# A change to a kernel

A Trainium2 kernel in Tile. Each change is traced through the code before it is run; then its result is given, and at the end why.

## The inputs

From the reference program:

~~~python
D_MODEL = 1024
BATCH = 1
SEQ = 128
DEPTH = 2
DEC_BATCH = 1
DEC_SEQ = 512
PAST_LEN = 128
GRID_W = 64
N_DIRS = 2
D_A = D_MODEL // 4
RW_HEAD = 64
H_A = D_A // RW_HEAD
LORA_W = 64
LORA_A = 64
LORA_G = 128
D_B = D_MODEL // 2
DIFF_DH = 64
H_B = D_B // (2 * DIFF_DH)
D_C = D_MODEL // 4
HY_ORDER = 2
HY_DIRS = 2
HY_BANDS = 16
HY_EMB = 1 + 2 * HY_BANDS
HY_FFN = 64
HY_TARGET = 1e-2
HY_SHORT_PCT = 0.3
HY_LONG_PCT = 1.5
D_FF = 4 * D_MODEL
ROPE_BASE = 10000.0
Q_BLOCK = 128
RMS_EPS = 1e-6
GN_EPS = 64e-5
COL_SIZES = (3 * D_A, 2 * LORA_W, 2 * LORA_A, LORA_G, D_B, D_B, D_B, 3 * D_C)
IN_COLS = sum(COL_SIZES)
kernel_name = 'hybrid_rwkv7_diffattn_hyena_dit_step'
_first_inputs = setup_inputs
_narrow_inputs = setup_inputs
~~~

The reference program's inputs, by name, type and shape:

~~~text
x_prompt: float32 [1, 128, 1024]
x_sample: float32 [1, 512, 1024]
state_rwkv: float32 [1, 2, 2, 4, 64, 64]
cache_k: float32 [1, 2, 128, 4, 2, 64]
cache_v: float32 [1, 2, 128, 4, 128]
c: float32 [1, 1024]
c_ctx: float32 [1024]
w_mod: float32 [2, 1024, 6144]
b_mod: float32 [2, 6144]
g_mix_pre: float32 [2, 1024]
g_mix_post: float32 [2, 1024]
g_ffn_pre: float32 [2, 1024]
g_ffn_post: float32 [2, 1024]
w_in: float32 [2, 1024, 3456]
rwkv_conv: float32 [2, 3, 768]
rwkv_w0: float32 [2, 2, 256]
rwkv_w2: float32 [2, 2, 64, 256]
rwkv_a0: float32 [2, 2, 256]
rwkv_a2: float32 [2, 2, 64, 256]
rwkv_g2: float32 [2, 128, 256]
rwkv_kk: float32 [2, 256]
rwkv_ka: float32 [2, 256]
rwkv_rk: float32 [2, 4, 64]
rwkv_ln_w: float32 [2, 256]
rwkv_ln_b: float32 [2, 256]
diff_lq1: float32 [2, 64]
diff_lk1: float32 [2, 64]
diff_lq2: float32 [2, 64]
diff_lk2: float32 [2, 64]
diff_subln: float32 [2, 128]
hy_conv_w: float32 [2, 3, 768]
hy_conv_b: float32 [2, 768]
hy_w1: float32 [2, 33, 64]
hy_b1: float32 [2, 64]
hy_freq: float32 [2, 64]
hy_w2: float32 [2, 64, 64]
hy_b2: float32 [2, 64]
hy_w3: float32 [2, 64, 1024]
hy_decay: float32 [2, 256]
hy_bias: float32 [2, 2, 256]
w_out: float32 [2, 1024, 1024]
w_ff1: float32 [2, 1024, 4096]
w_ff2: float32 [2, 4096, 1024]
~~~

## The kernel

This version passes the check below. Parts that the changes do not touch are left out, as marked.

~~~python
import math
from contextlib import ExitStack
import numpy as np
import concourse.bass as bass
import concourse.tile as tile
from concourse import mybir
F32 = mybir.dt.float32
F32R = mybir.dt.float32r
F16 = mybir.dt.float16
AF = mybir.ActivationFunctionType
ALU = mybir.AluOpType
AX = mybir.AxisListType
PSUM = bass.MemoryType.PSUM
P = 128
NL = 2
TL = 512
TC = 128
T = TL + TC
NT = T // P
D = 1024
KD = D // P
CW = math.exp(-0.5)
MAGIC = 1.5 * 2.0 ** 23
TWO_PI_HI = 6.28125
TWO_PI_LO = 2.0 * math.pi - 6.28125
V_GMP, V_GFP, V_RCONV, V_W0, V_A0, V_KK, V_KA, V_RK, V_LNW, V_LNB = 0, 8, 16, 34, 38, 42, 44, 46, 48, 50
V_HCONV, V_HCB, V_HBIAS, V_SUBLN, V_B1, V_FREQ, V_B2 = 52, 70, 76, 80, 81, 82, 83
NV = 84
def _round12(x):
    m, e = np.frexp(np.asarray(x, np.float64))
    return np.ldexp(np.rint(m * 4096.0) / 4096.0, e)
def _hl(c):
    h = _round12(c)
    return h.astype(np.float32), _round12(c - h).astype(np.float32)
def _consts():
# ... lines 36 to 50 left out
    hs = (f[:, None] // 64 == np.arange(2)[None]).astype(f32)
# ... lines 52 to 64 left out
    cs = np.stack([np.tile(np.cos(ang), (2, 1)), np.tile(np.sin(ang) * sgn, (2, 1))], 1)
# ... lines 66 to 87 left out
    def pack(ms):
        out = []
        for m in ms:
            h, l = _hl(m)
            for q in (h, l):
                out.append(q.reshape(-1, P, q.shape[1]).transpose(1, 0, 2).reshape(P, -1))
        return np.ascontiguousarray(np.stack(out, 1).reshape(P, -1))
# ... lines 95 to 99 left out
class Net:
    def __init__(self, ctx, tc, I, O, dbg=None, nl=NL):
        self.ctx, self.tc, self.nc, self.I, self.O = ctx, tc, tc.nc, I, O
        self.dbg = dbg or {}
        self.nl = nl
        self.n = 0
        self.rr = 0
    def psum(self, c, **kw):
        for nm, n in kw.items():
            self.n += 1
            setattr(self, nm, c.enter_context(self.tc.tile_pool(name=f"{nm}_{self.n}", bufs=n, space=PSUM,
                                                                reuse_waits="tile")))
    def sb(self, c, name, bufs, side=None):
        self.n += 1
        kw = {} if side is None else {"side": side}
        return c.enter_context(self.tc.tile_pool(name=f"{name}_{self.n}", bufs=bufs, reuse_waits="tile", **kw))
    def t(self, pool, shape, dt=F32, tag=None, nm=None, bufs=None):
        self.n += 1
        nm = nm or tag
        kw = {} if bufs is None else {"bufs": bufs}
        return pool.tile(shape, dt, name=f"{nm}_{self.n}", tag=tag, **kw)
    def split(self, h, l, src, he="v", le="v"):
        self.copy(he, h, src)
        eng = {"v": self.nc.vector, "g": self.nc.gpsimd}[le]
        eng.tensor_tensor(out=l, in0=src, in1=h.bitcast(F32), op=ALU.subtract)
    def copy(self, e, out, in_):
        if e == "a":
            self.nc.scalar.copy(out, in_)
        elif e == "v":
            self.nc.vector.tensor_copy(out, in_)
        else:
            self.nc.gpsimd.tensor_copy(out, in_)
    def pairA(self, dt, nm):
        x = self.t(self.pA, [P, 2, T], dt, "A", nm)
        return x[:, 0], x[:, 1]
    def pb2(self, nm="b2"):
        return self.t(self.b2, [P, 2, 512], F32, "b2", nm)
    def phz(self, nm="hz"):
        return self.t(self.hz, [P, 2, 512], F32, "hz", nm)
    def pb1(self, nm="b1"):
        return self.t(self.b1, [P, 512], F32, "b1", nm)
    def pc1(self, nm="c1"):
        return self.t(self.c1, [P, 512], F32, "c1", nm)
    def mm3(self, out, a, b, first, last):
        nc = self.nc
        nc.tensor.matmul(out, a[0], b[0], start=first, stop=False)
        nc.tensor.matmul(out, a[0], b[1], start=False, stop=False)
        nc.tensor.matmul(out, a[1], b[0], start=False, stop=last)
    def load_w(self, src, pool=None):
        nc = self.nc
        r = self.t(self.pwr, [P, 1024], F32, "wr")
        nc.sync.dma_start(r, src)
        if pool is None:
            h = self.t(self.pwh, [P, 1024], F32R, "wh")
            l = self.t(self.pwl, [P, 1024], F32R, "wl")
        else:
            h, l = (self.t(pool, [P, 1024], F32R, tg, bufs=4) for tg in ("sh", "sl"))
        self.rr += 1
        self.split(h, l, r, he="a" if self.rr % 2 else "v", le="g" if self.rr % 3 == 0 else "v")
        return h, l
    def col(self, i, n=1, p0=0, p1=P):
        return self.vec[p0:p1, i:i + n]
    def setup(self):
        nc, tc, ctx, I = self.nc, self.tc, self.ctx, self.I
        ep = lambda *a, **k: ctx.enter_context(tc.tile_pool(*a, **k))
# ... lines 165 to 167 left out
        self.pA = ep(name="A", bufs=8)
# ... lines 169 to 171 left out
        def cload(name, shape, dt=F32):
            x = self.t(pc, shape, dt, name)
            (nc.sync if dt == F32 else nc.gpsimd).dma_start(x, I["k_" + name])
            return x
# ... lines 176 to 197 left out
        nc, I = self.nc, self.I
# ... lines 199 to 225 left out
        nc, I = self.nc, self.I
        ps = self.t(self.pm, [P, 512], F32, self.pmtag, "psmod")
# ... lines 228 to 248 left out
    def mt(self, pool, nm):
        return self.t(pool, [P, T], F32, "S", nm)[:, :512]
    def mod_cols(self, rows, js):
        ps = self.t(self.pm, [P, 512], F32, self.pmtag, "pscol")
        for a, j in enumerate(js):
            for q in range(4):
                o = (a * 4 + q) * 2
                self.nc.tensor.matmul(ps[:, o:o + 2], rows[:, q * P:(q + 1) * P], self.i2[:, j], start=True, stop=True)
        return ps[:, :16].rearrange("p (k c) -> p k c", c=2)
    def mod_scale(self, ps, gi, nm, vec):
        g = self.t(self.pl, [P, KD, 2], F32, nm)
        self.nc.vector.scalar_tensor_tensor(out=g, in0=ps, scalar=1.0,
                                            in1=vec[:, gi:gi + 8].unsqueeze(2).to_broadcast([P, KD, 2]),
                                            op0=ALU.add, op1=ALU.mult)
        return g
    def mod_shift(self, ps, nm):
        s = self.t(self.pl, [P, KD, 2], F32, nm)
        self.nc.vector.tensor_copy(s, ps)
        return s
    def mod_rows(self, rows, js):
        d = self.t(self.pd, [2, 1024], F32, f"grow{self.n}")
        for a, j in enumerate(js):
            self.nc.sync.dma_start(d[:, a * 512:a * 512 + 512], rows[32 * j:32 * j + 2])
        return d
    def mod_gate(self, d, pool):
        out = []
        for c in range(2):
            g = self.t(pool, [P, 1024], F32, f"gate{c}", bufs=1)
            self.nc.sync.dma_start(g, d[c:c + 1].partition_broadcast(P))
            out.append(g.rearrange("p (a b) -> p a b", a=2))
        return out
    def mods(self, l, pool):
        rs = []
        yield from self.mod_group(l, 0, pool, rs)
        self.S1 = self.mod_shift(self.mod_cols(rs[0], (0, 1)), "S1")
        self.G1 = self.mod_scale(self.mod_cols(rs[0], (2, 3)), V_GMP, "G1", self.vecs[l])
        yield
    def mods_late(self, l, pool, out):
        rs = []
        yield from self.mod_group(l, 1, pool, rs)
        d1 = self.mod_rows(rs[0], (0, 1))
        S2 = self.mod_shift(self.mod_cols(rs[0], (2, 3)), "S2")
        yield
        yield from self.mod_group(l, 2, pool, rs)
        G2 = self.mod_scale(self.mod_cols(rs[1], (0, 1)), V_GFP, "G2", self.vecs[l])
        d2 = self.mod_rows(rs[1], (2, 3))
        out += [d1, S2, G2, d2]
        yield
        if l + 1 < self.nl:
            yield from self.mods(l + 1, pool)
    def rstd(self, pool, ss, n, eps, shape, nm="rstd"):
        r = self.t(pool, shape, F32, nm + "m")
        self.nc.gpsimd.tensor_scalar(out=r, in0=ss, scalar1=1.0 / n, scalar2=eps, op0=ALU.mult, op1=ALU.add)
        o = self.t(pool, shape, F32, nm)
        self.nc.gpsimd.tensor_tensor(out=o, in0=r, in1=self.mhalf[:shape[0]].to_broadcast(shape), op=ALU.pow)
        return o
    def denseA(self, src, act, apart=False):
        h, l = self.load_w(src)
        ps = self.pb2("psA")
        def mm(k, i, a, b, hf):
            self.nc.tensor.matmul(ps[:, hf, :320], (h, l)[a][:, k * P:(k + 1) * P],
                                  act[b][k][:, hf * 320:hf * 320 + 320],
                                  start=k == 0 and i == 0, stop=k == KD - 1 and i == 2)
# ... lines 312 to 323 left out
    def denseB(self, pss, srcs, act, order=None):
        n = len(srcs)
        order = order or range(n)
        for q, i in enumerate(order):
            w = self.load_w(srcs[i])
            for j in range(NT):
                self.pairs(pss[j], w, act, i, j, q == 0, q == n - 1)
    def pairs(self, ps, w, act, i, j, first, last):
        for kk in range(2):
            k = 2 * i + kk
            a = (act[0][k][:, j * P:(j + 1) * P], act[1][k][:, j * P:(j + 1) * P])
            b = (w[0][:, kk * 512:kk * 512 + 512], w[1][:, kk * 512:kk * 512 + 512])
            self.mm3(ps, a, b, first and kk == 0, last and kk == 1)
    def five(self):
        x, y = self.pb2("psB"), self.pb2("psB")
        return [x[:, 0], x[:, 1], y[:, 0], y[:, 1], self.pc1("psB1")]
    def dense_apart(self, srcs, act, pool):
        ws = [self.load_w(s, pool) for s in srcs]
        n = len(srcs)
        for j in range(NT):
            ps = self.pb1("psD") if j % 2 else self.pc1("psD")
            for i in range(n):
                self.pairs(ps, ws[i], act, i, j, i == 0, i == n - 1)
            yield j, ps
    def conv(self, u, w0, step, out, bias=None):
        nc = self.nc
        wm, wc, wp = (self.col(w0 + j * step) for j in range(3))
        if bias is None:
            nc.scalar.activation(out, u, AF.Copy, scale=wc)
        else:
            nc.scalar.activation(out, u, AF.Identity, scale=wc, bias=bias)
        for a, b in ((0, TL), (TL, T)):
            nc.vector.scalar_tensor_tensor(out=out[:, a + 1:b], in0=u[:, a:b - 1], scalar=wm, in1=out[:, a + 1:b],
                                           op0=ALU.mult, op1=ALU.add)
            nc.vector.scalar_tensor_tensor(out=out[:, a:b - 1], in0=u[:, a + 1:b], scalar=wp, in1=out[:, a:b - 1],
                                           op0=ALU.mult, op1=ALU.add)
    def h2(self, x):
        return x.rearrange("p (h n) -> p h n", h=2)
    def mm640(self, lhsT, rhs, parts=P):
        ps = self.phz("ps640")
        pairs = lhsT if isinstance(lhsT, list) else [(lhsT, rhs)]
        for hf in range(2):
            for i, (a, b) in enumerate(pairs):
                self.nc.tensor.matmul(ps[:parts, hf, :320], a, b[:, hf * 320:hf * 320 + 320],
                                      start=i == 0, stop=i == len(pairs) - 1)
        return ps[:parts, :, :320]
    def headscale(self, pool, sq, n, eps, fn):
        nc = self.nc
        ps = self.pb1("pshs")
        for j in range(NT):
            nc.tensor.matmul(ps[:, 2 * j:2 * j + 2], sq[:, j * P:(j + 1) * P], self.hsum, start=True, stop=True)
        m = self.t(pool, [P, 2 * NT], F32, "hsm")
        nc.vector.tensor_scalar(out=m, in0=ps[:, :2 * NT], scalar1=1.0 / n, scalar2=eps, op0=ALU.mult, op1=ALU.add)
        r = self.t(pool, [P, 2 * NT], F32, "hsr")
        nc.gpsimd.tensor_tensor(out=r, in0=m, in1=self.mhalf.to_broadcast([P, 2 * NT]), op=ALU.pow)
        rb = sq
        nc.vector.tensor_copy(rb.rearrange("p (j f) -> p j f", f=64), r.unsqueeze(2).to_broadcast([P, 2 * NT, 64]))
        yield
        for a, b in ((0, 384), (384, T)):
            ps = self.pb1("pshb")
            for j in range(a, b, P):
                nc.tensor.matmul(ps[:, j - a:j - a + P], rb[:, j:j + P], self.ident, start=True, stop=True)
            fn(slice(a, b), ps[:, :b - a])
            yield
    def attention(self, l, pool, fill):
        rope = self.t(self.pA, [P, 2, T], F32, "A", "rope")[:, :, :TL]
        self.nc.sync.dma_start(rope, self.I["k_rope"].rearrange("p (a b) -> p a b", a=2))
        heads, units = {}, []
        heads[0] = self.at_head(l, 0, rope, pool)
        stages = (self.at_scores, self.at_values, self.at_out)
        todo = [(h, j) for h in range(4) for j in range(NT)]
        for n in range(len(todo) + 2):
            if n < len(todo):
                h, j = todo[n]
                if j == 2 and h < 3:
                    heads[h + 1] = self.at_head(l, h + 1, rope, pool)
                units.append({"j": j, "h": h, "head": heads[h]})
            for k, f in enumerate(stages):
                if 0 <= n - k < len(todo):
                    f(units[n - k], pool)
            if n >= 16:
                next(fill, None)
    def at_head(self, l, h, rope, pool):
        nc, I = self.nc, self.I
        rot = [(i + 16) % 32 for i in range(32)]
        hs = slice(h * P, (h + 1) * P)
        kk = self.t(self.pA, [P, 2, T], F32, "A", "kk")
        uk, kr = kk[:, 0], kk[:, 1]
        uq = self.t(pool, [P, T], F32, "ql", bufs=1)
        nc.sync.dma_start(uk, self.Qd[4 + h])
        nc.sync.dma_start(uq, self.Qd[h])
        nc.sync.dma_start(kr[:, TL:], I["cache_kT"][l, h])
        vt = self.t(pool, [P, NT + 1, P], F32, "vt")
        nc.sync.dma_start(vt[:, :NT], self.Vd[:, :, hs])
        nc.sync.dma_start(vt[:, NT], I["cache_v"][l][:, hs])
        qp = self.t(self.pA, [P, 2, T], F32, "A", "qp")
        nc.gpsimd.memset(qp[64:, 0], 0.0)
        nc.gpsimd.memset(qp[:64, 1], 0.0)
        for src, isq in ((uk, 0), (uq, 1)):
            sh = self.t(pool, [P, TL], F32, "rsh", bufs=1)
            nc.vector.stream_shuffle(sh, src[:, :TL], rot)
            s2 = sh
            nc.gpsimd.tensor_tensor(out=s2, in0=sh, in1=rope[:, 1], op=ALU.mult)
            cs = self.t(pool, [P, TL], F32, "rcs", bufs=1)
            nc.vector.tensor_tensor(out=cs, in0=src[:, :TL], in1=rope[:, 0], op=ALU.mult)
            if isq:
                for m in range(2):
                    r = slice(64 * m, 64 * m + 64)
                    nc.vector.tensor_tensor(out=qp[r, m, :TL], in0=cs[r], in1=s2[r], op=ALU.add)
                    nc.scalar.copy(qp[r, m, TL:], src[r, TL:])
            else:
                nc.vector.tensor_tensor(out=kr[:, :TL], in0=cs, in1=s2, op=ALU.add)
        yb = self.t(pool, [P, T], F32, "yb", bufs=1)
        return {"uk": uk, "kr": kr, "qp": qp, "vt": vt, "yb": yb}
    def at_scores(self, u, pool):
        nc, H, j = self.nc, u["head"], u["j"]
        lat = j < 4
        nk = u["nk"] = T if lat else TC
        pm = []
        s = self.t(pool, [P, 2], F32, "asum")
        for m in range(2):
            q = H["qp"][:, m, j * P:(j + 1) * P]
            ps = self.t(self.pss, [P, 1024], F32, "pss")
            if lat:
                nc.tensor.matmul(ps[:, :TL], q, H["kr"][:, :TL], start=True, stop=True)
                nc.tensor.matmul(ps[:, TL:T], q, H["kr"][:, TL:], start=True, stop=True)
            else:
                nc.tensor.matmul(ps[:, :TC], q, H["uk"][:, TL:], start=True, stop=True)
            mn = self.t(pool, [P, 1], F32, "amin")
            nc.vector.tensor_reduce(out=mn, in_=ps[:, :nk], axis=AX.X, op=ALU.min)
            pe = self.t((self.pwh, self.pwl)[m], [P, 1024], F32, ("wh", "wl")[m], "pexp")[:, :T]
            nc.scalar.activation(pe[:, :nk], ps[:, :nk], AF.Exp, bias=mn, scale=-1.0, accum_out=s[:, m:m + 1])
            pm.append(pe)
        rc = self.t(pool, [P, 1], F32, "arec")
        nc.vector.reciprocal(rc, s[:, 1:2])
        cf = self.t(pool, [P, 1], F32, "acf")
        nc.vector.scalar_tensor_tensor(out=cf, in0=s[:, 0:1], scalar=rc, in1=self.nlam, op0=ALU.mult, op1=ALU.mult)
        e0 = u["e0"] = self.t(pool, [P, 1], F32, "ae0", bufs=4)
        nc.gpsimd.tensor_tensor(out=e0, in0=s[:, 0:1], in1=s[:, 0:1], op=ALU.mult)
        w = u["w"] = pm[0]
        nc.vector.scalar_tensor_tensor(out=w[:, :nk], in0=pm[1][:, :nk], scalar=cf, in1=w[:, :nk],
                                       op0=ALU.mult, op1=ALU.add)
    def at_values(self, u, pool):
        nc, w, nk, j = self.nc, u["w"], u["nk"], u["j"]
        wt = self.t(self.pwr, [P, 1024], F32, "wr", "awt")[:, :T]
        for i0 in range(0, nk, TL):
            w_ = min(TL, nk - i0)
            pst = self.pb1("pst")
            for i in range(w_ // P):
                nc.tensor.transpose(pst[:, i * P:(i + 1) * P], w[:, i0 + i * P:i0 + (i + 1) * P], self.ident)
            self.copy("a" if i0 or j % 2 else "v", wt[:, i0:i0 + w_], pst[:, :w_])
        pso = self.t(self.pso, [P, 512], F32, "pso")[:, :P]
        for i in range(nk // P):
            v = u["head"]["vt"][:, (i if i < 4 else NT) if j < 4 else 4]
            nc.tensor.matmul(pso, wt[:, i * P:(i + 1) * P], v, start=i == 0, stop=i == nk // P - 1)
        o = u["o"] = self.t(pool, [P, P], F32, "ao")
        nc.scalar.copy(o, pso)
    def at_out(self, u, pool):
        nc, o, j, yb = self.nc, u["o"], u["j"], u["head"]["yb"]
        on = self.t(pool, [P, P], F32, "aon")
        ss = self.t(pool, [P, 1], F32, "ass")
        nc.scalar.activation(on, o, AF.Square, accum_out=ss)
# ... lines 486 to 491 left out
        nc.tensor.transpose(psy, on, self.ident)
        nc.scalar.activation(yb[:, j * P:(j + 1) * P], psy, AF.Copy, scale=self.slw)
        if j == NT - 1:
            nc.sync.dma_start(self.Yd[2 + u["h"]], yb)
    def emit_mix(self, pool, tmp, mix, k):
        y = self.t(tmp, [P, T], F32, "ym")
        self.nc.sync.dma_start(y, self.Yd[k])
        x = self.t(pool, [P, 2, T], F32R, "M", bufs=8)
        self.split(x[:, 0], x[:, 1], y, "a", "g" if k % 3 == 2 else "v")
        mix[0][k], mix[1][k] = x[:, 0], x[:, 1]
        if "mix" in self.dbg:
            self.nc.sync.dma_start(self.dbg["mix"][k], y)
    @staticmethod
    def weave(*gens, back=None):
        gens = list(gens)
        while gens:
            for g in list(gens):
                try:
                    next(g)
                except StopIteration:
                    gens.remove(g)
            if back is not None:
                next(back, None)
    @staticmethod
    def mesh(*gens):
        gens = list(gens)
        while gens:
            for g in list(gens):
                try:
                    next(g)
                    yield
                except StopIteration:
                    gens.remove(g)
    @staticmethod
    def chain(*gens):
        for g in gens:
            yield from g
    def rw_operands(self, l, ur, pool, tmp):
        nc, I = self.nc, self.I
        pk, prw = pool
        ptmp, psm = tmp
        w2, a2 = (self.t(psm, [P, 256], F32, nm, bufs=1) for nm in ("w2", "a2"))
        g2 = self.t(prw, [P, 256], F32, "g2", bufs=1)
        for x, nm in ((w2, "w2"), (a2, "a2"), (g2, "g2")):
            nc.sync.dma_start(x, I[nm][l])
        smask = self.t(psm, [P, 2, NT, P], F16, "smask", bufs=1)
        nc.gpsimd.memset(smask, 1.0)
        nc.gpsimd.memset(smask[:, 0, :, 0:1], 0.0)
        nc.gpsimd.memset(smask[:, 1, :, P - 1:P], 0.0)
        self.npair = 0
        uw, ua, ug0 = ur[6:9]
        ug = self.t(pk, [P, T], F32, "ug", bufs=1)
        nc.scalar.activation(uw, uw, AF.Tanh)
        nc.scalar.activation(ug, ug0, AF.Tanh, scale=0.5)
        nc.vector.tensor_scalar(out=ug, in0=ug, scalar1=0.5, scalar2=0.5, op0=ALU.mult, op1=ALU.add)
        S = lambda nm: self.t(ptmp, [P, T], F32, "S", nm)
        self.rw = [{"ug": ug, "g2": g2} for _ in range(2)]
        def pair(nm):
            self.npair += 1
            if self.npair > 10:
                return self.t(self.pA, [P, 2, T], F32, "A", nm)
            return self.t(self.pA2, [P, 2, T], F32, "A2", nm)
        def start(p):
            w = self.rw[p]
            r, k, v = (ur[2 * i + p] for i in range(3))
            s = S("ksq")
            nc.scalar.activation(s, k, AF.Square, scale=self.col(V_KK + p))
            kk = S("kk")
            vt = self.t(pk, [P, T], F32, "vt")
            w.update(r=r, k=k, v=v, kk=kk, kds=self.t(pk, [P, T], F32, "bon"),
                     vt=vt.rearrange("p (j t) -> p j t", j=NT), s=[None] * 2, done=set())
            yield from self.headscale(psm, s, 0.25, 4e-12, lambda sl, bc: nc.vector.scalar_tensor_tensor(
                out=kk[:, sl], in0=k[:, sl], scalar=self.col(V_KK + p), in1=bc, op0=ALU.mult, op1=ALU.mult))
            yield from self.tokmajor(vt, v)
        def prep(p):
            return [self.rw_prep(l, p, d, self.rw[p], uw, ua, w2, a2, smask, S, pair, prw, psm) for d in range(2)]
        def tail(p):
            w = self.rw[p]
            for d in range(2):
                tok = pair("tok")
                w["s"][d]["tok"] = tok.rearrange("p q (j t) -> p q j t", j=NT)
                for q in range(2):
                    yield from self.tokmajor(tok[:, q], w["s"][d]["BK"][:, q].rearrange("p j t -> p (j t)"))
            kds = w["bon"] = w["kds"]
            nc.vector.scalar_tensor_tensor(out=kds, in0=w["r"], scalar=self.col(V_RK + p), in1=kds,
                                           op0=ALU.mult, op1=ALU.mult)
            yield from self.each640([(self.bones, kds)], lambda sl, ps: nc.vector.tensor_tensor(
                out=kds[:, sl], in0=w["v"][:, sl], in1=ps, op=ALU.mult))
        yield from self.mesh(start(0), start(1))
        yield from self.mesh(*prep(0))
        yield from self.mesh(tail(0), *prep(1))
        yield from tail(1)
    def rw_begin(self, pool, pG):
        nc = self.nc
        self.bp = [self.t(pool, [P, 2, 2, P], F32, f"bp{i}", bufs=1) for i in range(2)]
        for x in self.bp:
            nc.gpsimd.memset(x, 0.0)
        self.nbp = self.ng = 0
        def groups(p):
            ss = self.rw[p]["s"]
            g = [{"ent": [(ss[d], j) for j in ss[d]["order"][a:a + 2]]} for a in (0, 2) for d in range(2)]
            return g + [{"ent": [(ss[0], 4), (ss[1], 4)]}]
        self.gs = [groups(0), groups(1)]
        self.inv = [self.rw_inverse(G, pG, pool, i) for i, G in enumerate(self.gs[0] + self.gs[1])]
        for g in self.inv[:2]:
            for _ in range(2):
                next(g)
                yield
    def rw_scan(self, l, pool, pG, fin, back):
        nc = self.nc
        def one_dir(p, Gs, d):
            for G, idx in ((Gs[d], (0, 1)), (Gs[2 + d], (0, 1)), (Gs[4], (d,))):
                while "tf" not in G:
                    yield
                yield from self.rw_states(l, p, G, idx, w_[p]["vt"], w_[p]["y5"], w_[p]["done"], pool)
            ready[p] += 1
        def finish_when(p):
            while ready[p] < 2:
                yield
            yield from finish(p)
        def inv_at(g, tick):
            for _ in range(tick):
                yield
            yield from g
        def finish(p):
            w = self.rw[p]
            yacc, bon = w["yacc"], w["bon"]
            yc = self.t(fin, [P, T], F32, "yc", bufs=1)
            yield from self.each640([(self.bones, yacc)], lambda sl, ps: nc.vector.scalar_tensor_tensor(
                out=yc[:, sl], in0=ps, scalar=-1.0 / 64, in1=yacc[:, sl], op0=ALU.mult, op1=ALU.add))
            s = yacc
            nc.scalar.activation(s, yc, AF.Square)
            yield from self.headscale(pool, s, 64.0, 64e-5, lambda sl, bc: nc.vector.scalar_tensor_tensor(
                out=yc[:, sl], in0=yc[:, sl], scalar=self.col(V_LNW + p), in1=bc, op0=ALU.mult, op1=ALU.mult))
            nc.vector.scalar_tensor_tensor(out=yc, in0=yc, scalar=self.col(V_LNB + p), in1=bon,
                                           op0=ALU.add, op1=ALU.add)
            yield from self.each640([(w["g2"][:, p * P:(p + 1) * P], w["ug"])], lambda sl, ps: nc.vector.tensor_tensor(
                out=yc[:, sl], in0=yc[:, sl], in1=ps, op=ALU.mult))
            nc.sync.dma_start(self.Yd[p], yc)
        w_, ready = self.rw, [0, 0]
        for p in range(2):
            w_[p]["yacc"] = self.t(fin, [P, T], F32, "yacc")
            w_[p]["y5"] = w_[p]["yacc"].rearrange("p (j t) -> p j t", j=NT)
        gs = self.gs
        actors = [one_dir(p, gs[p], d) for p in range(2) for d in range(2)]
        actors += [inv_at(g, max(4 * i - 2, 0)) for i, g in enumerate(self.inv)]
        self.weave(*actors, finish_when(0), finish_when(1), back=back)
        for _ in back:
            pass
    def each640(self, pairs, fn):
        for hf in range(2):
            sl = slice(hf * 320, hf * 320 + 320)
            ps = self.pb1("ps640")[:, :320]
            for i, (a, b) in enumerate(pairs):
                self.nc.tensor.matmul(ps, a, b[:, sl], start=i == 0, stop=i == len(pairs) - 1)
            fn(sl, ps)
            yield
    def rw_prep(self, l, p, d, w, tw, ua, w2, a2, smask, S, pair, pool, psm):
        nc, I = self.nc, self.I
        r, k, kk, kds = w["r"], w["k"], w["kk"], w["kds"]
        fs = slice(p * P, (p + 1) * P)
        v5 = lambda x: x.rearrange("p (j t) -> p j t", j=NT)
        ds_ = slice(64 * d, 64 * d + 64)
        sw, aa = S("sw"), S("aa")
        nc.scalar.activation(self.h2(sw), self.mm640(w2[ds_, fs], tw[ds_]), AF.Tanh, scale=0.5,
                             bias=self.hb[:, 2 * d + p:2 * d + p + 1])
        yield
        nc.vector.tensor_scalar(out=sw, in0=sw, scalar1=0.5, scalar2=0.5, op0=ALU.mult, op1=ALU.add)
        nc.scalar.activation(self.h2(aa), self.mm640(a2[ds_, fs], ua[ds_]), AF.Tanh, scale=0.5,
                             bias=self.hb[:, 4 + 2 * d + p:5 + 2 * d + p])
        yield
        L = S("L")
        sm = smask[:, d].rearrange("p j t -> p (j t)")
        rev = slice(None) if d == 0 else slice(None, None, -1)
        nc.vector.tensor_tensor_scan(out=L[:, rev], data0=sm[:, rev], data1=sw[:, rev], initial=0.0,
                                     op0=ALU.mult, op1=ALU.add)
        mid, end = (63, 127) if d == 0 else (64, 0)
        yield
        pmid = self.t(pool, [P, NT], F32, "pmid", bufs=4)
        nc.scalar.activation(pmid, v5(L)[:, :, mid], AF.Exp, scale=-CW)
        lm = self.t(psm, [P, NT], F32, "lmid")
        nc.vector.tensor_copy(lm, v5(L)[:, :, mid])
        Lc = L
# ... lines 675 to 677 left out
        ZR = pair("ZR")
        Z, R = ZR[:, 0], ZR[:, 1]
        nc.scalar.activation(R, Lc, AF.Exp, scale=-CW)
        pend = self.t(pool, [P, NT], F32, "pend", bufs=4)
        nc.vector.tensor_copy(pend, v5(R)[:, :, end])
        nc.scalar.activation(Z, sw, AF.Exp, scale=-CW)
        pi = L
        nc.scalar.activation(pi, Lc, AF.Exp, scale=CW)
        nc.vector.scalar_tensor_tensor(out=Z, in0=Z, scalar=-2.0, in1=kk, op0=ALU.mult, op1=ALU.mult)
        nc.gpsimd.tensor_tensor(out=R, in0=R, in1=r, op=ALU.mult)
        yield
        BK = pair("BK")
        nc.vector.scalar_tensor_tensor(out=BK[:, 0], in0=aa, scalar=1.0, in1=kk, op0=ALU.add, op1=ALU.mult)
        nc.vector.tensor_tensor(out=BK[:, 0], in0=BK[:, 0], in1=pi, op=ALU.mult)
        nc.vector.tensor_scalar(out=aa, in0=aa, scalar1=self.hka[:, p:p + 1], scalar2=self.omka[:, p:p + 1],
# ... lines 693 to 703 left out
        s0 = self.t(psm, [P, 64], F32, "s0")
# ... lines 705 to 710 left out
        w["s"][d] = {"d": d, "order": order, "ZR": q4(ZR), "Z": v5(Z), "R": v5(R), "BK": q4(BK), "st": st, "cur": 0,
                "pmid": pmid, "pend": pend}
    def tokmajor(self, out, src):
        for a, b in ((0, 384), (384, T)):
            ps = self.pb1("pstr")
            for j in range(a, b, P):
                self.nc.tensor.transpose(ps[:, j - a:j - a + P], src[:, j:j + P], self.ident)
            self.nc.scalar.copy(out[:, a:b], ps[:, :b - a])
            yield
    def bank4(self, pool, tag):
        return self.t(pool, [P, 512], F32, tag).rearrange("p (u t) -> p u t", u=4)
    def rw_inverse(self, G, pG, pool, ci):
# ... lines 723 to 726 left out
        us = range(4)
# ... lines 728 to 749 left out
        H = lambda nm, bufs, dt=F16: self.t(pG, [P, 4, P], dt, nm, bufs=bufs)
# ... lines 751 to 759 left out
        ps = self.bank4(self.px, "px")
# ... lines 761 to 784 left out
        ps = self.bank4(self.px, "px")
# ... lines 786 to 789 left out
        ps = self.bank4(self.px, "px")
# ... lines 791 to 795 left out
    def rw_states(self, l, p, G, idx, vt, yacc, done, pool):
        nc, O = self.nc, self.O
        gb, gk, tf = G["gb"], G["gk"], G["tf"]
        for i in idx:
# ... lines 800 to 810 left out
            X = self.t(pool, [P, P], F32, "sX")
# ... lines 812 to 816 left out
            SA = self.t(pool, [P, P], F32, "sA")
# ... lines 818 to 854 left out
    def sinp(self, pool, out, x, shape):
        nc = self.nc
        q = self.t(pool, shape, F32, "hs", "hq")
        nc.vector.tensor_scalar(out=q, in0=x, scalar1=1.0 / (2.0 * math.pi), scalar2=MAGIC, op0=ALU.mult, op1=ALU.add)
        nc.vector.tensor_scalar(out=q, in0=q, scalar1=-MAGIC, scalar2=None, op0=ALU.add)
        nc.vector.scalar_tensor_tensor(out=x, in0=q, scalar=-TWO_PI_HI, in1=x, op0=ALU.mult, op1=ALU.add)
        nc.vector.scalar_tensor_tensor(out=x, in0=q, scalar=-TWO_PI_LO, in1=x, op0=ALU.mult, op1=ALU.add)
        nc.vector.tensor_scalar(out=x, in0=x, scalar1=3.14159250, scalar2=-3.14159250, op0=ALU.min, op1=ALU.max)
        nc.scalar.activation(out, x, AF.Sin)
    def hyena_filters(self, l, tp):
        nc, I = self.nc, self.I
# ... lines 866 to 954 left out
        nc.gpsimd.tensor_scalar(out=nrm[:, 4:], in0=nrm[:, 4:], scalar1=1.0 / 128, scalar2=None, op0=ALU.mult)
    def cload(self, pool, shape, src, tag, bufs):
        x = self.t(pool, shape, F32R, tag, bufs=bufs)
        self.nc.gpsimd.dma_start(x, src)
        return x
    def hyena_consts(self, pool):
        f = [self.cload(pool, [P, 1024], self.I["k_dftf"][:, i * 1024:(i + 1) * 1024], f"dftf{i}", 1) for i in range(4)]
        f = [x.rearrange("p (q k c) -> p q k c", q=2, k=2) for x in f]
        self.dftf = {(par, cs): f[2 * par + cs] for par in range(2) for cs in range(2)}
        c = self.cload(pool, [P, 1024], self.I["k_dftc"], "dftc", 1)
        self.dftc = c.rearrange("p (s q c) -> p s q c", s=4, q=2)
    def dft_piece(self, pool, src, par, cs):
        i = par * 2 + cs
        x = self.cload(pool, [P, 1024], self.I[src][:, i * 1024:(i + 1) * 1024], "dft", 4)
        return x.rearrange("p (q k c) -> p q k c", q=2, k=2)
    def long_conv(self, l, o, z, gate, pool, last=False):
        nc = self.nc
        nrm = self.nrm[l]
        H = lambda dt, nm: self.t(pool, [P, 512], dt, "H", nm, bufs=13)
        c2 = lambda x: x.rearrange("p (a c) -> p a c", c=256)
        F = []
        for cs in range(2):
# ... lines 977 to 995 left out
        Z = []
        for cs in range(2):
# ... lines 998 to 1013 left out
        ps = self.pb1("psz")
        for cs in range(2):
# ... lines 1016 to 1018 left out
        def cmul(zr, zi, fr, fi, w):
            t1, t2, t3 = (c2(H(F32, "cm"))[:, :w] for _ in range(3))
            nc.vector.tensor_tensor(out=t1, in0=zr, in1=fr, op=ALU.mult)
            nc.gpsimd.tensor_tensor(out=t2, in0=zi, in1=fi, op=ALU.mult)
            nc.vector.tensor_tensor(out=t1, in0=t1, in1=t2, op=ALU.subtract)
            nc.vector.tensor_tensor(out=t3, in0=zr, in1=fi, op=ALU.mult)
            nc.gpsimd.tensor_tensor(out=zi, in0=zi, in1=fr, op=ALU.mult)
            nc.vector.tensor_tensor(out=t3, in0=t3, in1=zi, op=ALU.add)
            return t1, t3
# ... lines 1028 to 1071 left out
    def hyena(self, l, x, pool):
        c = self.cload(pool, [P, 1024], self.I["k_dftc"], "dftc", 1)
        self.dftc = c.rearrange("p (s q c) -> p s q c", s=4, q=2)
        z1 = self.long_conv(l, 0, x[4:6], x[0:2], pool)
        z2 = self.long_conv(l, 1, z1, x[2:4], pool, True)
        for ct in range(2):
            self.nc.sync.dma_start(self.Yd[6 + ct], z2[ct])
# ... lines 1079 to 1092 left out
    def norm_tok(self, x, out, pool):
        nc = self.nc
        ss = self.t(pool, [P, 1], F32, "ss")
        nc.scalar.activation(out, x, AF.Square, accum_out=ss)
        r = self.rstd(pool, ss, D, 1e-6, [P, 1])
        nc.vector.tensor_scalar(out=out, in0=x, scalar1=r, scalar2=None, op0=ALU.mult)
    def act_tiles(self):
        x = [self.t(self.pA, [P, 2, T], F32R, "A", f"act{k}") for k in range(KD)]
        return [y[:, 0] for y in x], [y[:, 1] for y in x]
    def norm_feat(self, xn, j0, j1, G, S, act, pool):
# ... lines 1103 to 1105 left out
        for k in range(KD):
# ... lines 1107 to 1111 left out
            m = min(b, TL) - a
            nc.scalar.activation(y[:, :m], ps[:, :m], AF.Identity, scale=G[:, k, 0:1], bias=S[:, k, 0:1])
            if b > TL:
                nc.vector.tensor_scalar(out=y[:, m:w], in0=ps[:, m:w], scalar1=G[:, k, 1:2], scalar2=S[:, k, 1:2],
                                        op0=ALU.mult, op1=ALU.add)
            self.split(act[0][k][:, a:b], act[1][k][:, a:b], y[:, :w], "a" if k % 2 else "v", "g" if k % 4 == 0 else "v")
    def prologue(self, xsrc):
        nc = self.nc
        with ExitStack() as c:
            self.psum(c, b2=2, hz=1)
            ph = self.sb(c, "hf", 2, "right")
            pn = self.sb(c, "n", 2)
            px = self.sb(c, "nx", 5)
            self.pm, self.pmtag = self.b2, "b2"
            self.small(0)
# ... lines 1127 to 1131 left out
            for _ in mods:
                pass
            act = self.act_tiles()
            xn = []
            for j in range(NT):
# ... lines 1137 to 1139 left out
                self.norm_tok(x, y, pn)
                xn.append(y)
                if j == 2:
                    self.norm_feat(xn, 0, 3, self.G1, self.S1, act, pn)
# ... lines 1144 to 1147 left out
        return act
    def column(self, l, i, act, out, apart=False, scale=1.0):
        ps = self.denseA(self.I["w_in"][l, i], act, apart)
        self.nc.scalar.activation(self.h2(out), ps, AF.Copy, scale=scale)
        if "u" in self.dbg:
            self.nc.sync.dma_start(self.dbg["u"][i], out)
    def hyena_rwkv_columns(self, l, act, pR, ph):
        hx = []
        for i in range(6):
            u = self.t(ph, [P, T], F32, "uhr", bufs=2)
            self.column(l, 17 + i, act, u, i < 2)
            x = self.t(ph, [P, T], F32, f"hx{i}")
            self.conv(u, V_HCONV + i, 6, x, bias=self.col(V_HCB + i))
            hx.append(x)
        self.hyena(l, hx, ph)
        ur = [None] * 9
        for i in (6, 7, 8, 0, 2, 4, 1, 3, 5):
            x = self.t(pR, [P, T], F32, "S", f"u{i}")
            if i < 6:
                u = self.t(ph, [P, T], F32, "uhr", bufs=2)
                self.column(l, 8 + i, act, u)
                self.conv(u, V_RCONV + i, 6, x)
            else:
                self.column(l, 8 + i, act, x)
            ur[i] = x
        return ur
    def qkv_columns(self, l, act, pool):
        nc, I, O = self.nc, self.I, self.O
        for i in range(8):
            u = self.t(pool, [P, T], F32, "us")
            self.column(l, i, act, u, scale=-0.125 if i < 4 else 1.0)
            nc.sync.dma_start(self.Qd[i], u)
            if i >= 4:
                nc.sync.dma_start(O["ck"][l, i - 4], u[:, TL:])
        x, y = self.pb2("psB"), self.pb2("psB")
        pss = [x[:, 0], x[:, 1], y[:, 0], y[:, 1], self.phz("psB1")[:, 0]]
        self.denseB(pss, [I["w_v"][l, i] for i in range(4)], act)
        for j in range(NT):
            v = self.t(pool, [P, 512], F32, "vs")
            self.copy("v" if j % 2 else "a", v, pss[j])
            nc.sync.dma_start(self.Vd[:, j], v)
            if j == 4:
                nc.sync.dma_start(O["cv"][l], v)
    def layer(self, l, act, xsrc, xdst):
        nc, tc, I, O = self.nc, self.tc, self.I, self.O
        self.vec = self.vecs[l]
        last = l == self.nl - 1
        self.nlam, self.slw, self.omka, self.hb, self.hka = self.sm[l]
        dram = lambda nm, shape: self.t(self.pd, shape, F32, f"{nm}{l}")
        self.Yd = [dram(f"mix{i}_", [P, T]) for i in range(KD)]
        self.Qd = [dram(f"qk{i}_", [P, T]) for i in range(8)]
        x1d = dram("x1_", [NT, P, D])
        self.Vd = dram("v_", [P, NT, 512])
        late = []
        cR, c = ExitStack(), ExitStack()
        pR = self.sb(cR, "ur", 9, "right")
        with ExitStack() as c1:
            self.psum(c1, b2=2, hz=1)
            with ExitStack() as ch:
                ur = self.hyena_rwkv_columns(l, act, pR, self.sb(ch, "hy", 1))
            prw = self.sb(c, "rw", 2)
            pk = self.sb(c, "rk", 2)
            self.pA2 = self.sb(c, "ra", 10)
            ptmp, psm = self.sb(cR, "rt", 9, "right"), self.sb(cR, "rv", 2, "right")
            with ExitStack() as cq:
                pq = self.sb(cq, "qkv", 2)
                for _ in self.rw_operands(l, ur, (pk, prw), (ptmp, psm)):
                    pass
                self.qkv_columns(l, act, pq)
        cR.close()
        with ExitStack() as ca:
            self.psum(ca, pss=2, pst=1, pso=1)
            prs, prg = self.sb(c, "rs", 2, "right"), self.sb(c, "rg", 2, "right")
            self.attention(l, self.sb(ca, "at", 2), self.rw_begin(prs, prg))
        with c:
            self.psum(c, px=3, pq=2, pm=1)
            self.pmtag = "pm"
            pfin = self.sb(c, "rf", 2)
            pM = self.sb(c, "rm", 2)
            self.rw_scan(l, prs, prg, pfin, self.mods_late(l, pM, late))
        d1, S2, G2, d2 = late
        with ExitStack() as c0:
            self.psum(c0, b2=2, c1=2)
            pacc = self.sb(c0, "acc", 1)
            acc = [self.t(pacc, [P, D], F32, f"acc{j}") for j in range(NT)]
            with ExitStack() as c:
                pM = self.sb(c, "M", 1)
                px = self.sb(c, "x", 3)
                pm = self.sb(c, "nm", 2)
                pw = self.sb(c, "w4", 4)
                gate = self.mod_gate(d1, px)
                mix = [[None] * KD, [None] * KD]
                for k in (2, 3, 4, 5, 6, 7, 0, 1):
                    self.emit_mix(pM, pm, mix, k)
                pss = self.five()
                self.denseB(pss, [I["w_out"][l, 0, i] for i in range(4)], mix, (1, 2, 3, 0))
                for j in range(NT):
                    self.copy("a", acc[j][:, :512], pss[j])
                act = self.act_tiles()
                for j, ps in self.dense_apart([I["w_out"][l, 1, i] for i in range(4)], mix, pw):
# ... lines 1248 to 1256 left out
                self.norm_feat(acc, 3, 5, G2, S2, act, pm)
            px = self.sb(c0, "x", 2)
            pm = self.sb(c0, "nm", 2)
            gate = self.mod_gate(d2, px)
            pf = self.sb(c0, "f", 17)
            pw = self.sb(c0, "w4", 4)
            for ch in range(4):
                fh, fl = [], []
                for i in range(8):
# ... lines 1266 to 1271 left out
                    self.split(h, lo, r, "a", "v")
                    fh.append(h)
                    fl.append(lo)
                for hf in range(2):
                    src = [I["w_ff2"][l, ch, hf, i] for i in range(4)]
                    hs = slice(hf * 512, hf * 512 + 512)
                    if ch < 3 or hf == 0:
                        pss = self.five()
                        self.denseB(pss, src, (fh, fl))
                        for j in range(NT):
                            if ch == 0:
                                self.copy("a", acc[j][:, hs], pss[j])
                            else:
                                nc.vector.tensor_tensor(out=acc[j][:, hs], in0=pss[j], in1=acc[j][:, hs], op=ALU.add)
            if not last:
                act = self.act_tiles()
            for j, ps in self.dense_apart(src, (fh, fl), pw):
                x = self.t(px, [P, D], F32, "x")
                nc.sync.dma_start(x, x1d[j])
# ... lines 1291 to 1301 left out
    def run(self):
        self.setup()
        x0 = self.I["x"]
        xs = [x0] + [self.t(self.pd, [NT, P, D], F32, f"x2_{l}") for l in range(self.nl - 1)] + [self.O["y"]]
        self.Fd = [self.t(self.pd, [2, 2, P, 1280], F32, f"spec{l}") for l in range(self.nl)]
        act = self.prologue(x0)
        for l in range(self.nl):
            act = self.layer(l, act, xs[l], xs[l + 1])
_COLS_A = list(range(1152, 2176)) + list(range(0, 1152)) + list(range(2688, 3456))
def _arrays(inp):
    A = np.ascontiguousarray
# ... lines 1313 to 1328 left out
    def cols(x):
        return x.reshape(NL, -1, P).transpose(0, 2, 1)
    def pad(x):
        return np.concatenate([x, np.zeros_like(x)], 1)[:, :, None]
# ... lines 1333 to 1352 left out
_OUTS = {"y": (NT, P, D), "stT": (NL, 2, 2, P, 64), "ck": (NL, 4, P, P), "cv": (NL, P, 512)}
def _results(o):
    y = o["y"].reshape(T, D)
    st = o["stT"].reshape(NL, 2, 4, 64, 64).transpose(0, 1, 2, 4, 3)[None]
    ck = o["ck"].reshape(NL, 4, 2, 64, P).transpose(0, 4, 1, 2, 3)[None]
    cv = o["cv"].reshape(NL, P, 4, P)[None]
    A = np.ascontiguousarray
    return A(y[None, TL:]), A(y[None, :TL]), A(st), A(ck), A(cv)
def kernel(**inputs):
    import concourse.bacc as bacc
    from concourse.bass_utils import run_bass_kernel_spmd
    arrays = _arrays(inputs)
    nc = bacc.Bacc("TRN2", target_bir_lowering=False, num_devices=1)
    I = {k: nc.dram_tensor(f"in_{k}_dram", v.shape, mybir.dt.from_np(v.dtype), kind="ExternalInput").ap()
         for k, v in arrays.items()}
    O = {k: nc.dram_tensor(f"out_{k}_dram", s, F32, kind="ExternalOutput").ap() for k, s in _OUTS.items()}
    with tile.TileContext(nc, schedule_with_timeline_sim=True) as tc, ExitStack() as ctx:
        Net(ctx, tc, I, O).run()
    r = run_bass_kernel_spmd(nc, [{f"in_{k}_dram": v for k, v in arrays.items()}], core_ids=[0])
    return _results({k: r.results[0][f"out_{k}_dram"] for k in _OUTS})
~~~

## The check

Each version is built for the chip and then run in the instruction-level simulator with its race detector on. The run must end, and the outputs must be finite and agree with the reference within bounds. A version can fail by a data race, a semaphore race, a deadlock, NaN or inf, wrong values, a read of memory that it has not written, or a refusal by the build. The simulator fills memory that was never written with NaN and refuses most reads of bytes that still belong to an earlier tile. Tile gives a tile its slot at its first write; tiles of one tag take their slots in the order in which the code first writes them, while other ready work may be reordered; a deadlock over slots is found when the kernel is built.

## Change 1, to the kernel above

~~~diff
--- before.py
+++ after.py
@@ -385,56 +385,61 @@
                 nc.tensor.matmul(ps[:, j - a:j - a + P], rb[:, j:j + P], self.ident, start=True, stop=True)
             fn(slice(a, b), ps[:, :b - a])
             yield
-    def attention(self, l, pool, fill):
-        rope = self.t(self.pA, [P, 2, T], F32, "A", "rope")[:, :, :TL]
-        self.nc.sync.dma_start(rope, self.I["k_rope"].rearrange("p (a b) -> p a b", a=2))
-        heads, units = {}, []
-        heads[0] = self.at_head(l, 0, rope, pool)
+    def attention(self, l, pool, head, fill):
+        units = []
         stages = (self.at_scores, self.at_values, self.at_out)
         todo = [(h, j) for h in range(4) for j in range(NT)]
+        nxt = head
         for n in range(len(todo) + 2):
             if n < len(todo):
                 h, j = todo[n]
+                if j == 0:
+                    head = nxt
+                    self.at_v(l, h, head)
+                    head["yb"] = self.t(pool, [P, T], F32, "yb", bufs=1)
                 if j == 2 and h < 3:
-                    heads[h + 1] = self.at_head(l, h + 1, rope, pool)
-                units.append({"j": j, "h": h, "head": heads[h]})
+                    nxt = self.at_head(l, h + 1)
+                units.append({"j": j, "h": h, "head": head})
             for k, f in enumerate(stages):
                 if 0 <= n - k < len(todo):
                     f(units[n - k], pool)
             if n >= 16:
                 next(fill, None)
-    def at_head(self, l, h, rope, pool):
+        for _ in fill:
+            pass
+    def at_tile(self, nm):
+        return self.t(self.pA, [P, 2, T], F32, "A", nm)
+    def at_head(self, l, h):
         nc, I = self.nc, self.I
         rot = [(i + 16) % 32 for i in range(32)]
-        hs = slice(h * P, (h + 1) * P)
-        kk = self.t(self.pA, [P, 2, T], F32, "A", "kk")
-        uk, kr = kk[:, 0], kk[:, 1]
-        uq = self.t(pool, [P, T], F32, "ql", bufs=1)
-        nc.sync.dma_start(uk, self.Qd[4 + h])
-        nc.sync.dma_start(uq, self.Qd[h])
-        nc.sync.dma_start(kr[:, TL:], I["cache_kT"][l, h])
-        vt = self.t(pool, [P, NT + 1, P], F32, "vt")
-        nc.sync.dma_start(vt[:, :NT], self.Vd[:, :, hs])
-        nc.sync.dma_start(vt[:, NT], I["cache_v"][l][:, hs])
-        qp = self.t(self.pA, [P, 2, T], F32, "A", "qp")
+        kr = self.at_tile("kr").rearrange("p a t -> p (a t)")
+        nc.sync.dma_start(kr[:, TL:T], I["cache_kT"][l, h])
+        nc.sync.dma_start(kr[:, T:T + TC], self.Qd[4 + h][:, TL:])
+        qp = self.at_tile("qp")
         nc.gpsimd.memset(qp[64:, 0], 0.0)
         nc.gpsimd.memset(qp[:64, 1], 0.0)
-        for src, isq in ((uk, 0), (uq, 1)):
-            sh = self.t(pool, [P, TL], F32, "rsh", bufs=1)
-            nc.vector.stream_shuffle(sh, src[:, :TL], rot)
-            s2 = sh
-            nc.gpsimd.tensor_tensor(out=s2, in0=sh, in1=rope[:, 1], op=ALU.mult)
-            cs = self.t(pool, [P, TL], F32, "rcs", bufs=1)
-            nc.vector.tensor_tensor(out=cs, in0=src[:, :TL], in1=rope[:, 0], op=ALU.mult)
+        for m in range(2):
+            r = slice(64 * m, 64 * m + 64)
+            nc.sync.dma_start(qp[r, m, TL:], self.Qd[h][r, TL:])
+        for isq in range(2):
+            u, sh = (self.t(self.pS, [P, T], F32, "S", nm)[:, :TL] for nm in ("ql", "rsh"))
+            nc.sync.dma_start(u, self.Qd[h if isq else 4 + h][:, :TL])
+            nc.vector.stream_shuffle(sh, u, rot)
+            nc.gpsimd.tensor_tensor(out=sh, in0=sh, in1=self.rope[:, 1], op=ALU.mult)
+            nc.vector.tensor_tensor(out=u, in0=u, in1=self.rope[:, 0], op=ALU.mult)
             if isq:
                 for m in range(2):
                     r = slice(64 * m, 64 * m + 64)
-                    nc.vector.tensor_tensor(out=qp[r, m, :TL], in0=cs[r], in1=s2[r], op=ALU.add)
-                    nc.scalar.copy(qp[r, m, TL:], src[r, TL:])
+                    nc.vector.tensor_tensor(out=qp[r, m, :TL], in0=u[r], in1=sh[r], op=ALU.add)
             else:
-                nc.vector.tensor_tensor(out=kr[:, :TL], in0=cs, in1=s2, op=ALU.add)
-        yb = self.t(pool, [P, T], F32, "yb", bufs=1)
-        return {"uk": uk, "kr": kr, "qp": qp, "vt": vt, "yb": yb}
+                nc.vector.tensor_tensor(out=kr[:, :TL], in0=u, in1=sh, op=ALU.add)
+        return {"kr": kr, "qp": qp}
+    def at_v(self, l, h, head):
+        vt = self.at_tile("vt").rearrange("p a t -> p (a t)")[:, :(NT + 1) * P].rearrange("p (j t) -> p j t", t=P)
+        hs = slice(h * P, (h + 1) * P)
+        self.nc.sync.dma_start(vt[:, :NT], self.Vd[:, :, hs])
+        self.nc.sync.dma_start(vt[:, NT], self.I["cache_v"][l][:, hs])
+        head["vt"] = vt
     def at_scores(self, u, pool):
         nc, H, j = self.nc, u["head"], u["j"]
         lat = j < 4
@@ -446,9 +451,9 @@
             ps = self.t(self.pss, [P, 1024], F32, "pss")
             if lat:
                 nc.tensor.matmul(ps[:, :TL], q, H["kr"][:, :TL], start=True, stop=True)
-                nc.tensor.matmul(ps[:, TL:T], q, H["kr"][:, TL:], start=True, stop=True)
+                nc.tensor.matmul(ps[:, TL:T], q, H["kr"][:, TL:T], start=True, stop=True)
             else:
-                nc.tensor.matmul(ps[:, :TC], q, H["uk"][:, TL:], start=True, stop=True)
+                nc.tensor.matmul(ps[:, :TC], q, H["kr"][:, T:T + TC], start=True, stop=True)
             mn = self.t(pool, [P, 1], F32, "amin")
             nc.vector.tensor_reduce(out=mn, in_=ps[:, :nk], axis=AX.X, op=ALU.min)
             pe = self.t((self.pwh, self.pwl)[m], [P, 1024], F32, ("wh", "wl")[m], "pexp")[:, :T]
@@ -630,7 +635,7 @@
             nc.sync.dma_start(self.Yd[p], yc)
         w_, ready = self.rw, [0, 0]
         for p in range(2):
-            w_[p]["yacc"] = self.t(fin, [P, T], F32, "yacc")
+            w_[p]["yacc"] = self.t(self.pS, [P, T], F32, "S", "yacc")
             w_[p]["y5"] = w_[p]["yacc"].rearrange("p (j t) -> p j t", j=NT)
         gs = self.gs
         actors = [one_dir(p, gs[p], d) for p in range(2) for d in range(2)]
@@ -1171,23 +1176,28 @@
                 self.column(l, 8 + i, act, x)
             ur[i] = x
         return ur
-    def qkv_columns(self, l, act, pool):
+    def qkv_columns(self, l, act, pv):
         nc, I, O = self.nc, self.I, self.O
-        for i in range(8):
-            u = self.t(pool, [P, T], F32, "us")
-            self.column(l, i, act, u, scale=-0.125 if i < 4 else 1.0)
-            nc.sync.dma_start(self.Qd[i], u)
-            if i >= 4:
-                nc.sync.dma_start(O["ck"][l, i - 4], u[:, TL:])
+        for h in range(4):
+            for i in (4 + h, h):
+                u = self.t(self.pS, [P, T], F32, "S")
+                self.column(l, i, act, u, scale=-0.125 if i < 4 else 1.0)
+                nc.sync.dma_start(self.Qd[i], u)
+                if i >= 4:
+                    nc.sync.dma_start(O["ck"][l, i - 4], u[:, TL:])
+        self.rope = self.t(self.pS, [P, 2, TL], F32, "rope", bufs=1)
+        nc.sync.dma_start(self.rope, I["k_rope"].rearrange("p (a b) -> p a b", a=2))
+        head = self.at_head(l, 0)
         x, y = self.pb2("psB"), self.pb2("psB")
         pss = [x[:, 0], x[:, 1], y[:, 0], y[:, 1], self.phz("psB1")[:, 0]]
         self.denseB(pss, [I["w_v"][l, i] for i in range(4)], act)
         for j in range(NT):
-            v = self.t(pool, [P, 512], F32, "vs")
+            v = self.t(pv, [P, T], F32, "S", "vs")[:, :512]
             self.copy("v" if j % 2 else "a", v, pss[j])
             nc.sync.dma_start(self.Vd[:, j], v)
             if j == 4:
                 nc.sync.dma_start(O["cv"][l], v)
+        return head
     def layer(self, l, act, xsrc, xdst):
         nc, tc, I, O = self.nc, self.tc, self.I, self.O
         self.vec = self.vecs[l]
@@ -1200,6 +1210,7 @@
         self.Vd = dram("v_", [P, NT, 512])
         late = []
         cR, c = ExitStack(), ExitStack()
+        self.pS = self.sb(c, "q", 4, "right")
         pR = self.sb(cR, "ur", 9, "right")
         with ExitStack() as c1:
             self.psum(c1, b2=2, hz=1)
@@ -1208,23 +1219,19 @@
             prw = self.sb(c, "rw", 2)
             pk = self.sb(c, "rk", 2)
             self.pA2 = self.sb(c, "ra", 10)
-            ptmp, psm = self.sb(cR, "rt", 9, "right"), self.sb(cR, "rv", 2, "right")
-            with ExitStack() as cq:
-                pq = self.sb(cq, "qkv", 2)
-                for _ in self.rw_operands(l, ur, (pk, prw), (ptmp, psm)):
-                    pass
-                self.qkv_columns(l, act, pq)
+            ptmp, psm = self.sb(cR, "rt", 7, "right"), self.sb(cR, "rv", 2, "right")
+            for _ in self.rw_operands(l, ur, (pk, prw), (ptmp, psm)):
+                pass
+            head0 = self.qkv_columns(l, act, ptmp)
         cR.close()
+        prs, prg = self.sb(c, "rs", 2, "right"), self.sb(c, "rg", 2, "right")
         with ExitStack() as ca:
             self.psum(ca, pss=2, pst=1, pso=1)
-            prs, prg = self.sb(c, "rs", 2, "right"), self.sb(c, "rg", 2, "right")
-            self.attention(l, self.sb(ca, "at", 2), self.rw_begin(prs, prg))
+            self.attention(l, self.sb(ca, "at", 2), head0, self.rw_begin(prs, prg))
         with c:
             self.psum(c, px=3, pq=2, pm=1)
             self.pmtag = "pm"
-            pfin = self.sb(c, "rf", 2)
-            pM = self.sb(c, "rm", 2)
-            self.rw_scan(l, prs, prg, pfin, self.mods_late(l, pM, late))
+            self.rw_scan(l, prs, prg, self.sb(c, "rf", 1), self.mods_late(l, self.pS, late))
         d1, S2, G2, d2 = late
         with ExitStack() as c0:
             self.psum(c0, b2=2, c1=2)
~~~

### Trace

1. Hunks in order.
- `attention`: takes `head`; `at_v` and `yb` are made at `j == 0`; `fill` is drained at the end.
- `at_tile`, `at_head`: `kr` and `qp` in tag "A" (`pA`, bufs=8); `u`, `sh` in tag "S" of `pS`; new DMAs into `kr[:, T:T+TC]`, `qp[r, m, TL:]`.
- `at_v`: `vt` becomes an "A" tile.
- `at_scores`: key slices `kr[:, TL:T]`, `kr[:, T:T+TC]`.
- `rw_scan`: `yacc` moves to `pS`, tag "S".
- `qkv_columns`: columns reordered, `u` in `pS` "S", `rope` in `pS` under its own tag, `at_head(l, 0)` called before `denseB`, `v` in `ptmp` "S".
- `layer`: `pS` bufs=4; "rt" 9 to 7; "qkv" and "rm" pools removed; "rf" 2 to 1; `mods_late` uses `pS`.

The bodies of setup, mod_group, rw_prep, rw_states, rw_inverse and denseA are partly left out.

2. Tag "A" occupancy. `self.pA = ep(name="A", bufs=8)`. `act_tiles` makes `[self.t(self.pA, [P, 2, T], F32R, "A", f"act{k}") for k in range(KD)]` with KD = 1024/128 = 8. `prologue` calls it and `layer` receives the result as `act`. All 8 tiles are written by `norm_feat` through `self.split(act[0][k][:, a:b], act[1][k][:, a:b], ...)`. From then on 8 of 8 slots are held, each until its tile's last reader finishes.

3. Does `pair` put further tiles in "A"? It does so only when `self.npair > 10`. Calls: ZR and BK in each of 4 `rw_prep` runs give 8, and `tok` in 2 tails of 2 directions gives 4. That totals 12, against a threshold of 10 and "ra" bufs=10. Pairs 11 and 12 therefore go to `pA`. The order of first generator steps: prep(0) takes pairs 1 to 4. In `mesh(tail(0), *prep(1))` six more are taken, 5 to 10. `tail(1)` takes 11 and 12, its two `tok` tiles. So ten "A" tiles are asked for before the qkv columns: 8 `act` plus 2 `tok`.

4. How did the passing version survive that? The `tok` tiles of `tail(1)` are first written by `nc.scalar.copy(out[:, a:b], ps...)` in `tokmajor`. They need a slot that an `act` tile frees. The readers of `act` still to come were `column` and `denseB` in `qkv_columns`, writing tags "us", "vs", "b2", "hz" and the `load_w` tags. None of the printed writes was in "A", and other ready work may be reordered, so those ran first, `act` was released, and `tok` got slots. In the old code the first attention tile in "A" (`rope`) came after the last read of `act`.

5. New order in "A": act0..7, tok, tok, `kr`(0), `qp`(0), then `vt`(0). `head = self.at_head(l, 0)` now stands before `self.denseB(pss, [I["w_v"][l, i] ...], act)`. `kr`'s first write is `dma_start(kr[:, TL:T], I["cache_kT"][l, h])`, and it needs a slot. Every `act[k]` is read by `denseB`: `pairs` reads `act[0][k]`, `act[1][k]` with k = 2i + kk, i = 0..3. Question: does `denseB` depend on anything that waits for an "A" slot?

6. Dependencies of `denseB`. `load_w` uses tags "wr", "wh", "wl"; `at_head` touches none of them. PSUM: `x, y` in "b2" (bufs=2), last used by the columns for i = 7 and i = 3. Those are released by `activation(self.h2(out), ps, ...)` into `u` in `pS` "S". The 8 `u` tiles rotate through 4 slots, each released by its DMA to `Qd` and, for i >= 4, also the one to `O["ck"]`, and all precede the `at_head` tiles in tag order. `phz("psB1")` takes "hz" (bufs=1), last used by `mm640` in `rw_prep` p = 1, released by the Tanh into `sw`, `aa`. None of these waits on "A". After `denseB` trip i = 0, act0 and act1 are free for the two `tok`; after i = 1, act2 and act3 are free for `kr` and `qp`. The delay blocks the intended overlap but forms no cycle, as the held writes can be placed later.

7. "rt" at 7 slots, tag "S". Tiles in code order: ksq0, ksq1 (first write by Square), kk0, kk1, then per prep `sw`, `aa`, `L`. ksq is released after the second `pshb` matmuls. During prep(0): kk0, kk1, sw0, sw1, aa0, aa1 are 6, L of d = 0 is the 7th, L of d = 1 is the 8th. The ksq tiles are dead by then. Question: can the 8th get a slot? It needs one of the seven released without itself.
- kk1 is read in prep(1), whose tiles come later in tag order. Held.
- kk0 is read by d = 1's Z and BK. Z's Exp reads `sw`; BK d = 1 is multiplied by `pi`, but its first op reads only `aa`, `kk`.
- d = 0's chain: scan into L, Exp into R, Z, `pi`, BK, the `aa` update. Its outputs are pairs in "A2": ZR0 is pair 1, ZR1 pair 2, BK0 pair 3, BK1 pair 4, provided lines 675 to 677 yield as the rest does.

8. Tag order in "A2". ZR1's first write is `activation(R, Lc, AF.Exp, ...)`, which reads L of d = 1. BK0 follows ZR1 in code order if a `yield` separates them, and one does: the `yield` after `R = R * r`. So BK0 waits for L1, and L0 and aa0, both read by BK0, stay held. sw0 remains: its printed last reader is `activation(Z, sw, AF.Exp, scale=-CW)` into ZR0, pair 1, which needs only L0. sw0 is then released and L1 takes its slot. Any later read of `sw` would lie in lines 693 to 703, left out. In prep(1), kk0 is dead: kk1 plus 6 is 7, which fits. The five `v` tiles follow and are each freed by a DMA.

9. "A" during attention. Live: 2 `tok`, kr(h), qp(h), vt(h), kr(h+1), qp(h+1) from j = 2, which is 7. vt(h+1) at n = 5 is the 8th, while `at_values` of unit 4 still reads vt(h). At n = 7, kr(2) reuses kr(0)'s slot, dead since unit 4's scores. Peak 8 of 8 among these tiles.

10. Indices. Flat `kr` has 1280 columns: 0:512 roped keys, 512:640 cache, 640:768 context keys from `Qd[4+h][:, TL:]`; all three are written before `at_scores` reads them. `vt` uses 768 of 1280 columns. `qp`: memsets cover `[64:, 0]` and `[:64, 1]`; the DMA and the add cover the other halves. `u[r]` and `sh[r]` start on the same partition, 0 or 64. The shuffle reads `u` before the in-place multiply, both tracked on one tile. `yb` bufs=1: unit 4's `at_out` runs at n = 6, yb(1) is first written at n = 7.

11. `pS` "S" in the scan: two `yacc` hold 2 of 4 slots, and `mt` tiles share the other 2, the count that "rm" had. Which of `yacc` and these comes first in tag order goes by first write, not by the `self.t` calls; `rw_states` does not read `mods_late` results in printed lines. Draining `fill` advances at most 4 yields; n = 16..21 already gave 6 calls.

12. Space. In the Hyena phase `pS` is opened early: 4×2560 + 4096 = 14336 B per partition extra. In the qkv phase "rt" shrinks by 5120 B and "qkv" (2×2560 + 2×2048 = 9216 B) goes, a net of 0. The Hyena total cannot be formed from the printed lines.

13. Weighing. No certain fault is found. The riskiest new access is `kr`'s first write with all 8 "A" slots held; `denseB` reading `act` without any "A" dependency closes it (step 6). The 7-slot "rt" closes through sw0's release at the Z Exp. Open risks are a slot deadlock and 14336 B more in the Hyena phase. The forecast is a pass.

Verdict before the run: it passes the check (chance of passing: 57 in 100).

### Result

The version passed the check.

## Why change 1 passed

A near version deadlocked:

~~~text
DeadlockException: Deadlock detected!
Tile s0_738_3081 (needed by I-3082, InstDMACopy from kernel.py::710) is waiting for a slot of tag 's0' of pool 'rv_653' (bufs=2); all of that tag's slots are held by s0_703_2964, s0_706_2972.
Tile L_689_2915 (needed by I-2916, InstTensorScalarPtr from kernel.py::671) is waiting for a slot of tag 'S' of pool 'rt_652' (bufs=6); all of that tag's slots are held by aa_682_2894, aa_685_2900, kk_660_2827, kk_667_2843, sw_681_2893, sw_684_2899.
Tile ps640_714_2990 (needed by I-2991, InstMatmult from kernel.py::367) is waiting for a slot of tag 'hz' of pool 'hz_439' (bufs=1); all of that tag's slots are held by ps640_711_2984.
[cut]
~~~

From that version to this one:

~~~diff
--- before.py
+++ after.py
@@ -1193,5 +1193,5 @@
         self.denseB(pss, [I["w_v"][l, i] for i in range(4)], act)
         for j in range(NT):
-            v = self.t(pv, [P, 512], F32, "vs")
+            v = self.t(pv, [P, T], F32, "S", "vs")[:, :512]
             self.copy("v" if j % 2 else "a", v, pss[j])
             nc.sync.dma_start(self.Vd[:, j], v)
@@ -1220,9 +1220,8 @@
             pk = self.sb(c, "rk", 2)
             self.pA2 = self.sb(c, "ra", 10)
-            ptmp, psm = self.sb(cR, "rt", 6, "right"), self.sb(cR, "rv", 2, "right")
+            ptmp, psm = self.sb(cR, "rt", 7, "right"), self.sb(cR, "rv", 2, "right")
             for _ in self.rw_operands(l, ur, (pk, prw), (ptmp, psm)):
                 pass
-            with ExitStack() as cv:
-                head0 = self.qkv_columns(l, act, self.sb(cv, "vs", 2))
+            head0 = self.qkv_columns(l, act, ptmp)
         cR.close()
         prs, prg = self.sb(c, "rs", 2, "right"), self.sb(c, "rg", 2, "right")
~~~

The tightest place is tag "S" of pool "rt", cut from 9 to 7 slots by `self.sb(cR, "rt", 7, "right")`. In `self.mesh(*prep(0))` both directions run side by side while `kk` of p = 0 and p = 1 are live. Each direction first writes `sw` and `aa`, so 2 + 2 + 2 = 6 tiles hold slots before the first `L = S("L")`.

The rule: a tile takes its slot at its first write, as the check's description says, and keeps it until its last read or write finishes.

The near version had `"rt", 6`. Its message shows `L_689_2915` waiting in `rt_652` (bufs=6), with the slots held by `aa_682`, `aa_685`, `kk_660`, `kk_667`, `sw_681` and `sw_684`. None of them can be released. The scan reads `data1=sw[:, rev]` into L, `aa` is read by the first write of `BK`, which comes after `ZR` in tag "A2", and the first printed write of `ZR` reads L, and `kk` is read into `Z` and `BK`. The waits on 's0' and 'hz' are likely downstream. The build found the cycle, so no program resulted.

With 7 slots the first L is written. Direction 0 advances, finishes with its `sw`, and the second L takes that slot. Before the change, 9 slots held all 8 tiles at once. The five `vs` tiles now in "S" come later in tag order and are each freed by their DMAs.

On a chip. No chip run of this version is shown, and a pass in the simulator leaves that open.

The trace in hindsight. Step 7's count decided it: six held tiles, with the first L as the 7th. The near version's message lists exactly those six. 

Step 8 took sw0's release from its last printed reader, which rests on left-out lines of `rw_prep`. The order of the pairs follows from the printed `yield` after the multiply of `R` by `r`, so step 7's proviso about lines 675 to 677 was not needed. Steps 6 and 11 lean on left-out parts of `denseA`, `mod_group` and `rw_states`. Step 13 ranked `kr`'s first write as the riskiest access, but the run evidence points at "rt".

The pass settles both open doubts: the build found no slot deadlock in "A", "rt" or `pS`, and the extra 14336 B in the Hyena phase fit.

To carry over. When a change lowers `bufs` of a tag shared by interleaved generators, list the tiles of that tag live at each first write. Check that the next tile gets a slot without waiting on a holder whose last reader depends on it.
